# A change to a kernel

A Trainium2 kernel in raw Bass for eight cores. Each change is traced through the code before it is run; then its result is given, and at the end why.

## The inputs

From the reference program:

~~~python
D_MODEL = 1024
BATCH = 8
SEQ = 4096
DEPTH = 2
MEM_LEN = 256
BLOCK = 128
DIFF_HEADS = 8
DIFF_DK = 64
DIFF_DV = 2 * DIFF_DK
SWA_HEADS = 8
SWA_KV_HEADS = 2
SWA_HD = 64
WINDOW = 128
MEM_HEADS = 4
MEM_HD = 128
N_BRANCH = 3
D_FF = 2816
NEG_INF = -1e30
EPS = 1e-6
DIFF_QK_W = DIFF_HEADS * 2 * DIFF_DK
DIFF_V_W = DIFF_HEADS * DIFF_DV
SWA_Q_W = SWA_HEADS * SWA_HD
SWA_KV_W = SWA_KV_HEADS * SWA_HD
MEM_Q_W = MEM_HEADS * MEM_HD
GATE_W = N_BRANCH * D_MODEL
IN_SIZES = [DIFF_QK_W, DIFF_QK_W, DIFF_V_W, SWA_Q_W, SWA_KV_W, SWA_KV_W, MEM_Q_W, GATE_W]
IN_SPLITS = [int(v) for v in np.cumsum(IN_SIZES)[:-1]]
IN_W = int(sum(IN_SIZES))
kernel_name = "hybrid_gated_diffattn_swa_mem_macaron"
def setup_inputs(seed: int = 0) -> dict:
    key = jax.random.key(seed)
    ks = jax.random.split(key, 24)
    L, D, F = DEPTH, D_MODEL, D_FF
    def w(k, shape, fan_in):
        return jax.random.normal(k, shape, jnp.float32) * (fan_in ** -0.5)
    def gain(k, shape):
        return 1.0 + 0.01 * jax.random.normal(k, shape, jnp.float32)
    return {
        "x": jax.random.normal(ks[0], (BATCH, SEQ, D), jnp.float32),
        "mem": jax.random.normal(ks[1], (BATCH, MEM_LEN, D), jnp.float32),
        "ffn1_norm": gain(ks[2], (L, D)),
        "ffn1_wi": w(ks[3], (L, D, 2 * F), D),
        "ffn1_wo": w(ks[4], (L, F, D), F),
        "mix_norm": gain(ks[5], (L, D)),
        "w_in": w(ks[6], (L, D, IN_W), D),
        "diff_lambda": 0.1 * jax.random.normal(ks[7], (L, 4, DIFF_DK), jnp.float32),
        "diff_subnorm": gain(ks[8], (L, DIFF_DV)),
        "swa_sinks": 0.5 * jax.random.normal(ks[9], (L, SWA_HEADS), jnp.float32),
        "mem_norm": gain(ks[10], (L, D)),
        "w_mem_kv": w(ks[11], (L, D, 2 * MEM_Q_W), D),
        "w_br_diff": w(ks[12], (L, DIFF_V_W, D), DIFF_V_W),
        "w_br_swa": w(ks[13], (L, SWA_Q_W, D), SWA_Q_W),
        "w_br_mem": w(ks[14], (L, MEM_Q_W, D), MEM_Q_W),
        "w_out": w(ks[15], (L, D, D), D),
        "ffn2_norm": gain(ks[16], (L, D)),
        "ffn2_wi": w(ks[17], (L, D, 2 * F), D),
        "ffn2_wo": w(ks[18], (L, F, D), F),
        "final_norm": gain(ks[19], (D,)),
    }
~~~

## The kernel

This version passes the check below. Parts that the changes do not touch are left out, as marked.

~~~python
import math
import numpy as np
from contextlib import ExitStack
import concourse.bass as bass
import concourse.mybir as mybir
from concourse.bass_utils import run_bass_kernel_spmd
F32 = mybir.dt.float32
BF16 = mybir.dt.bfloat16
ALU = mybir.AluOpType
AF = mybir.ActivationFunctionType
D = 1024
S = 4096
# ... lines 13 to 18 left out
T = 512
NT = S // T
KC = D // 128
NJ = DFF // 128
NJP = NJ // 2
NEG = -30000.0
# ... lines 25 to 29 left out
TOT = 196608
VS = 130
OR = 129
# ... lines 33 to 35 left out
class Res:
    __slots__ = ("name", "writers", "readers", "base", "dead")
    def __init__(self, name="", base=()):
        self.name = name
        self.writers = []
        self.readers = []
        self.base = list(base)
        self.dead = False
# ... lines 44 to 52 left out
class Rec:
    def __init__(self, nc, stack):
        self.nc = nc
        self.ops = {e: [] for e in ENGS}
        self.esem = {e: stack.enter_context(nc.semaphore("s_" + e)) for e in ENGS if e != "sp"}
# ... lines 58 to 64 left out
    def op(self, eng, fn, reads=(), writes=(), dma=False, over=()):
# ... lines 66 to 112 left out
    def plan(self):
        seen = {e: {} for e in ENGS}
        esem = set(id(s) for s in self.esem.values())
        for o in self.seq:
# ... lines 117 to 124 left out
            for k, (sem, val, d) in want.items():
                if any(x is not d and x.snap.get(k, 0) >= val for _, _, x in want.values()):
                    continue
                o.waits.append((sem, val))
# ... lines 129 to 137 left out
    def emit(self):
# ... lines 139 to 150 left out
        with nc.Block() as block:
            def run(ename):
                def body(eng):
                    for o in self.ops[ename]:
# ... lines 155 to 158 left out
                        ins = o.fn(eng)
                        if o.dma:
                            ins.then_inc(o.tok[0], 16)
                        elif o.needed:
                            ins.then_inc(o.tok[0], 1)
# ... lines 164 to 172 left out
        self.res = res
        self.lo = lo
# ... lines 175 to 177 left out
class Mem:
# ... lines 179 to 183 left out
    def span(self, off, size, mir=None):
        mir = self.mir if mir is None else mir
        lo = TOT - off - size if mir else off
# ... lines 187 to 190 left out
    def alloc(self, off, size, name, mir=None):
        lo, hi = self.span(off, size, mir)
# ... lines 193 to 209 left out
        res = Res(name, base)
# ... lines 211 to 214 left out
    def free(self, *bufs):
        for b in bufs:
            for e in self.live:
                if e[2] is b.res:
                    e[3] = True
        for f in self.on_free:
            f()
class Loader:
    def __init__(self, mem):
        self.mem = mem
        self.q = []
    def add(self, off, size, fn, mir=None, ready=None):
        lo, hi = self.mem.span(off, size, mir)
        self.q.append((lo, hi, fn, ready))
    def pump(self):
        while self.q:
            lo, hi, fn, ready = self.q[0]
# ... lines 232 to 237 left out
def mm_group(ps, pairs, start=True, stop=True, skip=False):
    def fn(e):
        ins = None
        n = len(pairs)
        for i, (l, r) in enumerate(pairs):
            ins = e.matmul(ps, lhsT=l, rhs=r, start=(start and i == 0), stop=(stop and i == n - 1),
                           skip_group_check=skip)
        return ins
    return fn
# ... lines 247 to 252 left out
def _build(nc, stack):
    rec = Rec(nc, stack)
    g = Ctx()
    g.nc, g.rec = nc, rec
    def din(name, shape, dt=F32):
        return nc.dram_tensor(name, list(shape), dt, kind="ExternalInput").ap()
    def scr(name, shape, dt):
        return nc.dram_tensor(name, list(shape), dt, kind="Internal").ap()
# ... lines 261 to 296 left out
    def sb(name, shape, dt):
        return stack.enter_context(nc.sbuf_tensor(name, list(shape), dt))
    g.BIG = sb("BIG", [128, TOT // 2], BF16)
    g.mem = Mem(g.BIG)
    g.wl = Loader(g.mem)
    g.al = Loader(g.mem)
    g.mem.on_free = [g.wl.pump, g.al.pump]
    g.PS = stack.enter_context(nc.psum_tensor("PS", [128, 4096], F32))
    g.psum = [g.PS[:, i * 512:(i + 1) * 512] for i in range(8)]
    g.psr = [Res("ps%d" % i) for i in range(8)]
    g.W = {}
    g.rc = Res("const")
# ... lines 309 to 315 left out
    g.nhalf = g.small[:, 60:64]
    rec.op("dve", lambda e: e.memset(g.nhalf, -0.5), writes=[g.rc])
    g.qpat = sb("qpat_sb", [128, T], BF16)
# ... lines 319 to 344 left out
    rec = g.rec
# ... lines 346 to 362 left out
        mem = g.mem
# ... lines 364 to 377 left out
        g, rec = self.g, self.g.rec
# ... lines 379 to 391 left out
def prologue(g):
    rec, mem, sm = g.rec, g.mem, g.small
    mem.mir = False
# ... lines 395 to 443 left out
    for l in range(DEPTH):
# ... lines 445 to 447 left out
        for a in range(2):
# ... lines 449 to 454 left out
            rec.op("dve", lambda e, x=x, b=b, c=c, km=km: e.scalar_tensor_tensor(out=x.ap, in0=b.f32,
                                                                                 scalar=sm[:, c:c + 1], in1=km.f32,
                                                                                 op0=ALU.mult, op1=ALU.mult),
                   reads=[b.res, r_st, km.res], writes=[x.res])
            rec.op("sp", lambda e, x=x, l=l, a=a: e.dma_start(out=g.MN[l, a * 128:(a + 1) * 128, :], in_=x.ap),
                   reads=[x.res], writes=[g.r_MN[l]], dma=True)
        mem.free(km)
def load_T(g, buf, src, t, r_src, nw, c0=0, nc8=8, n=T):
    assert len(r_src.writers) == nw, (r_src.name, t, len(r_src.writers), nw)
    out = buf.ap[:, c0 * n:(c0 + nc8) * n].rearrange("p (c n) -> p c n", c=nc8)
    g.rec.op("sp", lambda e: e.dma_start(out=out, in_=src, transpose=True) if t is None else
             e.dma_start(out=out, in_=src[t * T:(t + 1) * T, :], transpose=True),
             reads=[r_src], writes=[buf.res], dma=True)
def request_ffn(g, l, which, mir):
    rec, mem = g.rec, g.mem
# ... lines 470 to 472 left out
    for jp in range(NJP):
        off = OFF_FFN["wi"] + 8192 * jp
        def fn(jp=jp, off=off):
            b = mem.alloc(off, 8192, "wi", mir)
            g.W[("wi", key, jp)] = b
            v = b.ap.rearrange("p (c a n) -> p c a n", c=KC, a=2)
# ... lines 479 to 502 left out
def precast_ops(g, l, which):
    rec = g.rec
# ... lines 505 to 507 left out
    for jp in range(NJP):
        g.r_W16[("wi", key, jp)] = Res("W16")
        for a in range(2):
            def fn(jp=jp, a=a):
                dst = g.WI16[key][jp].rearrange("p (c a n) -> p c a n", c=KC, a=2)[:, :, a, :]
                c0 = a * DFF + jp * 256
                rec.op("pool", lambda e: e.dma_start(out=dst, in_=wi_d[:, :, c0:c0 + 256]),
                       writes=[g.r_W16[("wi", key, jp)]], dma=True)
            out.append(fn)
    for jp in range(NJP):
        g.r_W16[("wo", key, jp)] = Res("W16")
# ... lines 519 to 522 left out
        out.append(fn)
    return out
def ffn(g, l, which):
    rec, mem = g.rec, g.mem
# ... lines 527 to 530 left out
    mem.mir = mir
# ... lines 532 to 545 left out
    for t in range(NT):
# ... lines 547 to 551 left out
        for j in range(NJ):
            jp, jj = j // 2, j % 2
            wb = g.W[("wi", key, jp)]
            for part in range(2):
                pi = part * 2 + j % 2
                prs = []
                for c in range(KC):
                    o0 = c * 512 + part * 256 + jj * 128
                    prs.append((wb.ap[:, o0:o0 + 128], xb.ap[:, c * T:(c + 1) * T]))
                rec.op("pe", mm_group(g.psum[pi], prs), reads=[wb.res, xb.res], writes=[g.psr[pi]])
            sj, hj = sa[j % 2], hidb[j]
            rec.op("act", lambda e, j=j, sj=sj: e.activation(out=sj.f32, in_=g.psum[j % 2], func=AF.Silu),
                   reads=[g.psr[j % 2]], writes=[sj.res])
            rec.op("dve", lambda e, j=j, sj=sj, hj=hj: e.tensor_tensor(out=hj.ap, in0=sj.f32, in1=g.psum[2 + j % 2],
                                                                       op=ALU.mult),
# ... lines 567 to 569 left out
            if t == NT - 1 and jj == 1:
                mem.free(wb)
        if t >= NT - 2:
            mem.free(xb)
# ... lines 574 to 585 left out
        for s in range(4):
            b = rb[s]
            for n in range(2):
                pi = 4 + (2 * s + n) % 4
                for j0, j1 in ([(j, j + 1) for j in range(NJ)] if s == 0 and n == 0 else [(0, NJ)]):
                    prs, rd = [], []
                    for j in range(j0, j1):
                        wb = g.W[("wo", key, j // 2)]
                        o0 = (j % 2) * D + n * 512
                        prs.append((hidb[j].ap[:, s * 128:(s + 1) * 128], wb.ap[:, o0:o0 + 512]))
                        rd += [hidb[j].res, wb.res]
                    rec.op("pe", mm_group(g.psum[pi], prs, start=(j0 == 0), stop=(j1 == NJ)), reads=rd,
                           writes=[g.psr[pi]])
                ro = b.f32[:, n * 512:(n + 1) * 512]
                rec.op("dve", lambda e, ro=ro, pi=pi: e.scalar_tensor_tensor(out=ro, in0=g.psum[pi], scalar=0.5, in1=ro,
                                                                             op0=ALU.mult, op1=ALU.add),
# ... lines 602 to 604 left out
            if s + 2 < 4:
                rb.append(ld(s + 2))
# ... lines 607 to 609 left out
            else:
                rec.op("sp", lambda e, r0=r0, b=b: e.dma_start(out=g.R[r0:r0 + 128, :], in_=b.f32), reads=[b.res],
# ... lines 612 to 614 left out
        if t == NT - 1:
            mem.free(*[g.W[("wo", key, jp)] for jp in range(NJP)])
    mem.free(*(hidb + sa + rows.bufs()))
    g.rows = None
def final_rows(g, rows, b, kg, r0):
    rec = g.rec
    last = rows_norm(g, b.f32, b.res, rows, 0, kg, b.f32, b.res)
    def fin():
        last()
        g.rec.outs.append(rec.op("sp", lambda e: e.dma_start(out=g.out[r0:r0 + 128, :], in_=b.f32), reads=[b.res],
# ... lines 625 to 639 left out
def request_mix(g, l):
    rec, mem = g.rec, g.mem
# ... lines 642 to 645 left out
    def wsm():
        b = mem.alloc(O_WSM, KC * SM_W * 2, "wsm", mir)
        g.W[("wsm", l)] = b
        v = b.ap.rearrange("p (c n) -> p c n", c=KC)
# ... lines 650 to 652 left out
    def wkd():
        b = mem.alloc(O_WKD, KC * 256 * 2, "wkd", mir)
        g.W[("wkd", l)] = b
        v = b.ap.rearrange("p (c n) -> p c n", c=KC)
        for kv in range(2):
            for half in range(2):
                o = kv * 128 + half * 64
# ... lines 660 to 667 left out
    g.wl.add(O_WSM, KC * SM_W * 2, wsm, mir)
    g.wl.add(O_WKD, KC * 256 * 2, wkd, mir)
# ... lines 670 to 681 left out
    for t in range(1, NT):
        g.al.add(O_UT + 8192 * (7 - t), 8192, lambda t=t: ut(t), mir,
                 ready=(lambda: len(g.r_XN[NT - 1].writers) == 4 and g.rows is None) if t == 7 else None)
    def wd(h):
        b = mem.alloc(6144 * (7 - h), 6144, "wdiff", mir)
        g.W[("wd", l, h)] = b
        v = b.ap.rearrange("p (a c n) -> p a c n", a=3, c=KC)
        for a in range(3):
            c0 = a * 1024 + h * 128
            rec.op("pool", lambda e, a=a, c0=c0: e.dma_start(out=v[:, a, :, :], in_=wv[:, :, c0:c0 + 128]),
                   writes=[b.res], dma=True)
    for h in range(8):
        g.wl.add(6144 * (7 - h), 6144, lambda h=h: wd(h), mir)
def swa_mem(g, l):
    rec, mem, sm = g.rec, g.mem, g.small
    mir = l == 1
    mem.mir = mir
# ... lines 699 to 719 left out
    mv3 = mv.ap.rearrange("p (b n) -> p b n", n=VS)
# ... lines 721 to 728 left out
    def proj(t):
# ... lines 730 to 733 left out
        def q(cs):
            pi = pjbank()
            ps = g.psum[pi]
            rec.op("pe", mm_group(ps, [(Wsm(c, 3072 + cs * 128), U(c)) for c in range(KC)]),
                   reads=[wsm.res, g.uT[t].res], writes=[g.psr[pi]])
            o = cs * 1024
            rec.op("dve", lambda e: e.tensor_scalar(out=QZ[b].ap[0:64, o:o + T], in0=ps[0:64, :], scalar1=0.125,
                                                    scalar2=None, op0=ALU.mult), reads=[g.psr[pi]], writes=[QZ[b].res])
            rec.op("act", lambda e: e.mul(out=QZ[b].ap[64:128, o + T:o + 2 * T], in_=ps[64:128, :], mul=0.125),
                   reads=[g.psr[pi]], writes=[QZ[b].res])
        def k(kv):
            pi = pjbank()
            ps = g.psum[pi]
            rec.op("pe", mm_group(ps, [(wkd.ap[:, c * 256 + kv * 128:c * 256 + (kv + 1) * 128], U(c)) for c in range(KC)]),
                   reads=[wkd.res, g.uT[t].res], writes=[g.psr[pi]])
            kd = KD[t % 3]
            rec.op("dve", lambda e: e.tensor_copy(out=kd.ap[:, kv * T:(kv + 1) * T], in_=ps), reads=[g.psr[pi]],
                   writes=[kd.res])
        def v():
            pi = pjbank()
            ps = g.psum[pi]
            ub = g.uT[t].ap
            def mm(e):
                ins = None
                for blk in range(4):
                    for c in range(KC):
                        o = c * T + blk * 128
                        ins = e.matmul(ps[:, blk * 128:(blk + 1) * 128], lhsT=ub[:, o:o + 128], rhs=Wsm(c, 3712),
                                       start=(c == 0), stop=(c == KC - 1))
                return ins
            rec.op("pe", mm, reads=[wsm.res, g.uT[t].res], writes=[g.psr[pi]])
            vd = V1[t % 3].ap.rearrange("p (b n) -> p b n", n=V1W)[:, :, 0:64]
            rec.op("dve", lambda e: e.tensor_copy(out=vd, in_=ps.rearrange("p (b n) -> p b n", n=64)),
                   reads=[g.psr[pi]], writes=[V1[t % 3].res])
        def m(hm):
            pi = pjbank()
            ps = g.psum[pi]
            rec.op("pe", mm_group(ps, [(Wsm(c, 3840 + hm * 128), U(c)) for c in range(KC)]),
                   reads=[wsm.res, g.uT[t].res], writes=[g.psr[pi]])
            rec.op("act", lambda e: e.copy(out=QM[b].ap[:, hm * T:(hm + 1) * T], in_=ps), reads=[g.psr[pi]],
                   writes=[QM[b].res])
        for kv in range(2):
            out.append(lambda kv=kv: k(kv))
        out.append(v)
        for cs in range(4):
            out.append(lambda cs=cs: q(cs))
        for hm in range(4):
            out.append(lambda hm=hm: m(hm))
# ... lines 782 to 788 left out
    for hm in range(4):
        pi = pjbank()
        ps = g.psum[pi]
        rec.op("pe", mm_group(ps[:, 0:MEM], [(WM(c, hm * 128, 128), memT.ap[:, c * MEM:(c + 1) * MEM]) for c in range(KC)]),
               reads=[wm[0].res, wm[1].res, memT.res], writes=[g.psr[pi]])
        rec.op("dve", lambda e, hm=hm, ps=ps: e.tensor_copy(out=mk.ap[:, hm * MEM:(hm + 1) * MEM], in_=ps[:, 0:MEM]),
               reads=[g.psr[pi]], writes=[mk.res])
    for mc in range(2):
        pi = pjbank()
        ps = g.psum[pi]
        rec.op("pe", mm_group(ps, [(memT.ap[:, c * MEM + mc * 128:c * MEM + (mc + 1) * 128], WM(c, 512, 512))
                                   for c in range(KC)]),
               reads=[wm[0].res, wm[1].res, memT.res], writes=[g.psr[pi]])
        rec.op("dve", lambda e, mc=mc, ps=ps: e.tensor_copy(out=mv3[:, 4 * mc:4 * mc + 4, 0:128],
                                                            in_=ps.rearrange("p (b n) -> p b n", n=128)),
               reads=[g.psr[pi]], writes=[mv.res])
    mem.free(wm[0], wm[1], memT)
# ... lines 806 to 808 left out
    dens = [(sm[:, 32 + 4 * i:36 + 4 * i], Res("den")) for i in range(2)]
    denm = [(sm[:, 8 + 2 * i:10 + 2 * i], Res("denm")) for i in range(2)]
# ... lines 811 to 817 left out
    def emit_qk(it, i, t):
        b = t % 2
        sb_i = i % 2
        Sb = g.psum[sb_i]
        p = P[i % 4]
        if it[0] == "s":
            _, qb, cs = it
            kv = cs // 2
            n = 4 * t + qb
            ws = (1,) if n == 0 else (0, 1)
            def qk(e):
                ins = None
                first = True
                for hh in range(2):
                    for w in ws:
                        o = cs * 1024 + hh * T + qb * 128
                        ins = e.matmul(Sb[:, hh * 256 + w * 128:hh * 256 + (w + 1) * 128], lhsT=kblk(kv, n - 1 + w),
                                       rhs=QZ[b].ap[:, o:o + 128], start=first, stop=False, skip_group_check=True)
                        first = False
                mb = C_SWAMB + 2 * cs * 256
                if n == 0:
                    for hh in range(2):
                        ins = e.matmul(Sb[:, hh * 256 + 128:hh * 256 + 256], lhsT=g.identb,
                                       rhs=g.cb[:, mb + hh * 256 + 128:mb + hh * 256 + 256], start=False, stop=(hh == 1),
                                       skip_group_check=True)
                else:
                    ins = e.matmul(Sb, lhsT=g.identb, rhs=g.cb[:, mb:mb + 512], start=False, stop=True,
                                   skip_group_check=True)
                return ins
            rd = [QZ[b].res, KD[(n // 4) % 3].res, g.rc]
            if n > 0:
                rd.append(KD[((n - 1) // 4) % 3].res)
# ... lines 850 to 857 left out
        else:
            _, hm, mc = it
            rec.op("pe", mm_group(Sb, [(mk.ap[:, hm * MEM + mc * 128:hm * MEM + (mc + 1) * 128],
# ... lines 861 to 865 left out
    def emit_pv(it, i, t):
        p = P[i % 4]
        if it[0] == "s":
            _, qb, cs = it
            kv = cs // 2
            n = 4 * t + qb
# ... lines 872 to 875 left out
            def pv(e):
                ins = None
                for hh in range(2):
                    r = (cs % 2) * 2 + hh
                    for w in ws:
                        ins = e.matmul(g.psum[bk][:, r * 65:(r + 1) * 65],
                                       lhsT=p.ap[:, hh * 256 + w * 128:hh * 256 + (w + 1) * 128],
                                       rhs=vblk(kv, n - 1 + w), start=(r == 0 and w == ws[0]), stop=(w == 1),
                                       skip_group_check=True)
                return ins
            rd = [p.res, V1[(n // 4) % 3].res]
            if n > 0:
                rd.append(V1[((n - 1) // 4) % 3].res)
            rec.op("pe", pv, reads=rd, writes=[g.psr[bk]])
            if cs % 2 == 1:
# ... lines 891 to 893 left out
                o3 = g.psum[bk][:, 0:260].rearrange("p (h n) -> p h n", n=65)
# ... lines 895 to 897 left out
                o = qb * 512 + h0 * 64
                rec.op("dve", lambda e: e.tensor_tensor(
                    out=osb.ap[:, o:o + 256].rearrange("p (h n) -> p h n", n=64), in0=o3[:, :, 0:64],
                    in1=den[:, 0:4].unsqueeze(2).to_broadcast([128, 4, 64]), op=ALU.mult),
                    reads=[g.psr[bk], r_den], writes=[osb.res])
        else:
# ... lines 904 to 906 left out
            for half in range(2):
                bk = 2 + (nob[0] - 1 + half) % 4
                def pvm(e, half=half, bk=bk):
                    ins = None
                    for q2 in range(2):
                        qb = half * 2 + q2
                        ins = e.matmul(g.psum[bk][:, q2 * OR:(q2 + 1) * OR], lhsT=p.ap[:, qb * 128:(qb + 1) * 128],
                                       rhs=mv.ap[:, (mc * 4 + hm) * VS:(mc * 4 + hm) * VS + OR],
                                       start=(mc == 0 and q2 == 0), stop=(mc == 1), skip_group_check=True)
                    return ins
                rec.op("pe", pvm, reads=[p.res, mv.res], writes=[g.psr[bk]])
                if mc == 1:
                    den, r_den = denm[nden[1] % 2]
                    nden[1] += 1
                    o3 = g.psum[bk][:, 0:2 * OR].rearrange("p (h n) -> p h n", n=OR)
                    rec.op("dve", lambda e, o3=o3, den=den: e.reciprocal(out=den, in_=o3[:, :, 128]), reads=[g.psr[bk]],
                           writes=[r_den])
                    ov = omb.ap.rearrange("p (q n) -> p q n", q=4)[:, half * 2:half * 2 + 2, hm * 128:(hm + 1) * 128]
                    rec.op("dve", lambda e, o3=o3, ov=ov, den=den: e.tensor_tensor(
                        out=ov, in0=o3[:, :, 0:128], in1=den.unsqueeze(2).to_broadcast([128, 2, 128]),
                        op=ALU.mult), reads=[g.psr[bk], r_den], writes=[omb.res])
    for t in range(NT):
        items = [("s", qb, cs) for qb in range(4) for cs in range(4)] + [("m", hm, mc) for hm in range(4) for mc in range(2)]
        fill = proj(t + 1) if t + 1 < NT else []
        nf = len(fill)
        if t == NT - 1:
            mem.free(wsm, wkd)
            att_begin(g, l)
        for i, it in enumerate(items):
            emit_qk(it, nit[0] + i, t)
            while fill and (nf - len(fill)) * 22 <= i * nf:
                fill.pop(0)()
# ... lines 939 to 943 left out
        rec.op("sp", lambda e, r0=r0: e.dma_start(out=g.OS[r0:r0 + T, :].rearrange("(q p) n -> p q n", p=128),
                                                  in_=osb.ap.rearrange("p (q n) -> p q n", q=4)),
               reads=[osb.res], writes=[g.r_OS[t]], dma=True)
        rec.op("sp", lambda e, r0=r0: e.dma_start(out=g.OM[r0:r0 + T, :].rearrange("(q p) n -> p q n", p=128),
                                                  in_=omb.ap.rearrange("p (q n) -> p q n", q=4)),
               reads=[omb.res], writes=[g.r_OM[t]], dma=True)
    mem.free(*(P + KD + V1 + QZ + QM + [mk, mv, osb, omb]))
O_KA = 114688
O_VH = 147456
O_QA = 164096
# ... lines 954 to 961 left out
def ka_init(g, l, kb):
    rec, mem = g.rec, g.mem
    out = []
    for m in range(2):
        b = mem.alloc(O_KA + 16384 * kb + 8192 * m, 8192, "KA")
        lo = 64 * (1 - m)
        rec.op("pool", lambda e, b=b, lo=lo: e.memset(b.ap[lo:lo + 64, :], 0.0), writes=[b.res])
        rec.op("pool", lambda e, b=b, lo=lo: e.dma_start(out=b.ap[lo:lo + 3, :], in_=g.kpat_d[:, :]), writes=[b.res],
               dma=True, over=[b.res])
        out.append(b)
    return out
def att_begin(g, l):
    g.KA = [ka_init(g, l, 0), None]
def diff_attention(g, l):
    rec, mem, sm = g.rec, g.mem, g.small
    mir = l == 1
    mem.mir = mir
    li = 0.8 - 0.6 * math.exp(-0.3 * l)
    g.KA[1] = ka_init(g, l, 1)
    KA = g.KA
    KAr = [[Res("KA", [(w, True) for m in range(2) for w in KA[kb][m].res.writers]) for t in range(NT)] for kb in range(2)]
    Vh = [mem.alloc(O_VH + 8320 * b, 8320, "Vh") for b in range(2)]
    for b in range(2):
        v3 = Vh[b].ap.rearrange("p (k n) -> p k n", n=VS)
        rec.op("pool", lambda e, v3=v3: e.memset(v3[:, :, 128:VS], 1.0), writes=[Vh[b].res])
    Vr = [[Res("Vh", [(w, True) for w in Vh[b].res.writers]) for t in range(NT)] for b in range(2)]
    NQ = 3
    QA = [[mem.alloc(O_QA + 2048 * b + 1024 * m, 1024, "QA") for m in range(2)] for b in range(NQ)]
    for b in range(NQ):
        for m in range(2):
            lo = 64 * (1 - m)
            rec.op("dve", lambda e, b=b, m=m, lo=lo: e.memset(QA[b][m].ap[lo:lo + 64, :], 0.0), writes=[QA[b][m].res])
    Pd = [mem.alloc(O_PD + 2048 * b, 2048, "Pd") for b in range(NPD)]
    Osb = [mem.alloc(O_OSB + 4128 * b, 4128, "Osb") for b in range(2)]
    Ab = mem.alloc(O_A, 4096, "A")
    t0 = mem.alloc(O_T0, 2048, "t0")
    on = [mem.alloc(O_ON + 1024 * b, 1024, "on") for b in range(2)]
    rsb = [mem.alloc(O_RS + 128 * b, 128, "rs") for b in range(2)]
    rec.op("sp", lambda e: e.dma_start(out=g.dgain[:], in_=g.dsub_d[l].partition_broadcast(128)),
           writes=[g.r_dgain], dma=True)
    rec.op("dve", lambda e: e.tensor_scalar(out=g.dgain[:], in0=g.dgain[:], scalar1=1.0 - li, scalar2=None, op0=ALU.mult),
           reads=[g.r_dgain], writes=[g.r_dgain])
    lam = sm[:, l * 4 + 2:l * 4 + 3]
    PJ = 7
    qhead = [None] * NQ
    Sslot = [g.PS[:, 0:1024], g.PS[:, 1024:2048]]
    r_S = [[g.psr[0], g.psr[1]], [g.psr[2], g.psr[3]]]
    def O(r):
        o = (4 + r // 3) * 512 + (r % 3) * OR
        return g.PS[:, o:o + OR]
# ... lines 1012 to 1073 stand in the diff
        for qt in range(NT):
            for kb in range(4 * (qt + 1)):
                steps.append((h, qt, kb))
    HS = 144
    LEAD = 50
    fill = []
    for h in range(8):
        for t in range(NT):
            due = h * HS + 2 * t * (t + 1)
            for i, f in enumerate(pieces(h, t)) if not (h == 0 and t < 3) else ():
                plan = min(h * HS - LEAD + (t * 12 + i) * HS / 96.0, due - 14 + i)
                if i >= 8:
                    hp, tp = (h, t - NQ) if t >= NQ else (h - 1, t - NQ + NT)
                    plan = max(plan, hp * HS + 2 * (tp + 1) * (tp + 2))
# ... lines 1088 to 1094 stand in the diff
    request_merge(g, l)
    request_ffn(g, l, 1, not mir)
    pending = []
    def pv(h, qt, kb, pb):
        hb = h % 2
        j0 = max(kb - 4 * qt, 0)
        for bk in range(3):
            rs_ = [r for r in range(3 * bk, min(3 * bk + 3, 8)) if r // 2 >= j0]
            if not rs_:
                continue
            def mm(e, rs_=rs_):
                ins = None
                for r in rs_:
                    j, m = r // 2, r % 2
                    ins = e.matmul(O(r), lhsT=Pd[pb].ap[:, m * T + j * 128:m * T + (j + 1) * 128],
                                   rhs=Vh[hb].ap[:, kb * VS:kb * VS + OR], start=(kb == 0 and r % 3 == 0),
                                   stop=(kb == 4 * qt + j), skip_group_check=True)
                return ins
            rec.op("pe", mm, reads=[Pd[pb].res, Vr[hb][kb // 4]], writes=[g.psr[4 + bk]])
        dl = kb - 4 * qt
        if dl >= 1:
            evict(dl - 1, nep[0] % 2)
        if dl == 3:
            epilogue(h, qt)
    def evict(bk, eb):
        n = 3 if bk < 2 else 2
        rec.op("dve", lambda e: e.tensor_copy(out=Osb[eb].f32[:, bk * 3 * OR:(bk * 3 + n) * OR],
                                              in_=g.psum[4 + bk][:, 0:n * OR]),
               reads=[g.psr[4 + bk]], writes=[Osb[eb].res])
    nep = [0]
    def epilogue(h, qt):
# ... lines 1126 to 1133 left out
        def e1():
            rec.op("dve", lambda e: e.reciprocal(out=r8[:, 0:8], in_=O3[:, :, 128]), reads=[Osb[eb].res], writes=[r_rs])
            rec.op("dve", lambda e: e.tensor_scalar(out=rl[:, :, 1], in0=rl[:, :, 1], scalar1=lam, scalar2=None,
                                                    op0=ALU.mult), reads=[r_rs, g.r_sm], writes=[r_rs])
            rec.op("dve", lambda e: e.tensor_tensor(out=A3, in0=O3[:, :, 0:128],
                                                    in1=r8[:, 0:8].unsqueeze(2).to_broadcast([128, 8, 128]), op=ALU.mult),
                   reads=[Osb[eb].res, r_rs], writes=[Ab.res])
        def e2():
            rec.op("dve", lambda e: e.tensor_tensor(out=t03, in0=A4[:, :, 0, :], in1=A4[:, :, 1, :], op=ALU.add),
                   reads=[Ab.res], writes=[t0.res])
            rec.op("pool", lambda e: e.tensor_tensor(out=Ab.f32[:, 0:512], in0=t0.f32, in1=t0.f32, op=ALU.mult),
                   reads=[t0.res], writes=[Ab.res])
        def e3():
            rec.op("dve", lambda e: e.reduce_sum(out=r8[:, 8:12], in_=A3[:, 0:4, :], axis=mybir.AxisListType.X),
                   reads=[Ab.res], writes=[r_rs])
            rec.op("pool", lambda e: e.tensor_scalar(out=r8[:, 8:12], in0=r8[:, 8:12], scalar1=1.0 / 128, scalar2=EPS,
                                                     op0=ALU.mult, op1=ALU.add), reads=[r_rs], writes=[r_rs])
            rec.op("pool", lambda e: e.tensor_tensor(out=r8[:, 12:16], in0=r8[:, 8:12], in1=g.nhalf, op=ALU.pow),
                   reads=[r_rs, g.rc], writes=[r_rs])
        def e4(js):
            for j in js:
                rec.op("dve", lambda e, j=j: e.scalar_tensor_tensor(
                    out=on[eb].ap[:, j * 128:(j + 1) * 128], in0=t0.f32[:, j * 128:(j + 1) * 128],
                    scalar=r8[:, 12 + j:13 + j], in1=g.dgain[:], op0=ALU.mult, op1=ALU.mult),
                    reads=[t0.res, r_rs, g.r_dgain], writes=[on[eb].res])
            if js[-1] == 3:
                r0 = qt * T
                rec.op("sp", lambda e: e.dma_start(
                    out=g.OD[r0:r0 + T, h * 128:(h + 1) * 128].rearrange("(j p) n -> p j n", p=128),
                    in_=on[eb].ap.rearrange("p (j n) -> p j n", j=4)), reads=[on[eb].res], writes=[g.r_OD[qt]], dma=True)
        pending.append((nst[0] + 1, e1))
        pending.append((nst[0] + 2, e2))
        pending.append((nst[0] + 4, e3))
        pending.append((nst[0] + 6, lambda: e4((0, 1))))
        pending.append((nst[0] + 7, lambda: e4((2, 3))))
    nst = [0]
    queue = []
    for i, (h, qt, kb) in enumerate(steps):
        nst[0] = i
        while fill and fill[0][1] <= i:
            fill.pop(0)[4]()
        hb = h % 2
        sl = i % 2
        pb = i % NPD
        qb = (h * NT + qt) % NQ
        dl = kb - 4 * qt
        c0 = 128 * dl if dl > 0 else 0
        def qk(e):
            ins = None
            for m in range(2):
                Sb = Sslot[sl][:, m * T:(m + 1) * T]
                ins = e.matmul(Sb[:, c0:T], lhsT=KA[hb][m].ap[:, kb * 128:(kb + 1) * 128], rhs=QA[qb][m].ap[:, c0:T],
                               start=True, stop=(dl < 0), skip_group_check=True)
                if dl >= 0:
                    ins = e.matmul(Sb[:, c0:c0 + 128], lhsT=g.identb, rhs=g.tri, start=False, stop=True,
                                   skip_group_check=True)
            return ins
        rec.op("pe", mk_qk(KA, QA, Sslot, g, hb, sl, qb, kb, dl, c0),
               reads=[KAr[hb][kb // 4], QA[qb][0].res, QA[qb][1].res, g.rc], writes=r_S[sl])
        bias = 2.0 ** (-(h + 1)) * 128.0 * dl
        rec.op("act", lambda e, pb=pb, c0=c0, bias=bias, sl=sl: e.activation(
            out=Pd[pb].ap.rearrange("p (m n) -> p m n", m=2)[:, :, c0:T],
            in_=Sslot[sl].rearrange("p (m n) -> p m n", m=2)[:, :, c0:T], func=AF.Exp, bias=bias),
            reads=r_S[sl], writes=[Pd[pb].res])
        while pending and pending[0][0] <= i:
            pending.pop(0)[1]()
        if fill and fill[0][0] <= i:
            fill.pop(0)[4]()
        if pre and (npre - len(pre)) * (6 * HS) <= i * npre:
            pre.pop(0)()
        queue.append((h, qt, kb, pb))
        if len(queue) > LAG:
            pv(*queue.pop(0))
    while queue:
        nst[0] += 1
        pv(*queue.pop(0))
    while pending:
# ... lines 1211 to 1216 stand in the diff
                KA[kb][m].res.readers += KAr[kb][t].readers
                KA[kb][m].res.writers += KAr[kb][t].writers
    for b in range(2):
        for t in range(NT):
            Vh[b].res.readers += Vr[b][t].readers
            Vh[b].res.writers += Vr[b][t].writers
    mem.free(*(KA[0] + KA[1] + Vh + [q for qq in QA for q in qq] + Pd + Osb + [Ab, t0] + on + rsb))
def mk_qk(KA, QA, Sslot, g, hb, sl, qb, kb, dl, c0):
    def qk(e):
        ins = None
        for m in range(2):
            Sb = Sslot[sl][:, m * T:(m + 1) * T]
            ins = e.matmul(Sb[:, c0:T], lhsT=KA[hb][m].ap[:, kb * 128:(kb + 1) * 128], rhs=QA[qb][m].ap[:, c0:T],
                           start=True, stop=(dl < 0), skip_group_check=True)
            if dl >= 0:
                ins = e.matmul(Sb[:, c0:c0 + 128], lhsT=g.identb, rhs=g.tri, start=False, stop=True,
                               skip_group_check=True)
        return ins
    return qk
O_BR = (81920, 86016, 73728, 77824, 65536, 69632, 106496, 110592)
O_M2WO = 90112
O_U = (49152, 114688)
O_ODT = (57344, 122880)
O_OSMT = (188416, 131072)
O_MG = 139264
O_SG = 147456
O_M = 159744
OFF_M2 = {"rt": (165888, 169984, 174080, 184320), "junk": 178176, "xr": (180224, 182272)}
def request_merge(g, l):
    rec, mem = g.rec, g.mem
    mir = l == 1
    wv = g.w_in[l].rearrange("(c p) n -> p c n", p=128)
    def wg(oc):
        b = mem.alloc(6144 * (7 - oc), 6144, "wg", mir)
        g.W[("wg", l, oc)] = b
        v = b.ap.rearrange("p (a c n) -> p a c n", a=3, c=KC)
# ... lines 1253 to 1290 left out
    g.al.add(O_ODT[0], 8192, od0, mir, ready=lambda: len(g.r_OD[0].writers) == 8 and not g.r_OD[0].readers)
    g.al.add(O_U[0], 8192, u0, mir)
def merge(g, l):
    rec, mem = g.rec, g.mem
    mir = l == 1
    mem.mir = mir
# ... lines 1297 to 1301 left out
    def lo(b, t):
        load_T(g, mos[b], g.OS, t, g.r_OS[t], 1, 0, 4)
        load_T(g, mos[b], g.OM, t, g.r_OM[t], 1, 4, 4)
    lo(0, 0)
# ... lines 1306 to 1314 left out
    def gates(t, oc):
# ... lines 1316 to 1318 left out
        for br in range(3):
            s = sg[nsg[0] % 6]
            nsg[0] += 1
            out.append(s)
            rec.op("pe", mm_group(g.psum[br], [(w.ap[:, br * 1024 + c * 128:br * 1024 + (c + 1) * 128],
                                                mu[b].ap[:, c * T:(c + 1) * T]) for c in range(KC)]),
                   reads=[w.res, mu[b].res], writes=[g.psr[br]])
            rec.op("act", lambda e, br=br, s=s: e.activation(out=s.f32, in_=g.psum[br], func=AF.Sigmoid),
                   reads=[g.psr[br]], writes=[s.res])
        return out
    def branches(t, oc, sgs):
        b = t % 2
        w = g.W[("br", l, oc)]
        for br, k0, nk, src, o in ((0, 0, 8, mod[b], 0), (1, 8, 4, mos[b], 0), (2, 12, 4, mos[b], 4)):
            rec.op("pe", mm_group(g.psum[3 + br], [(w.ap[:, (k0 + k) * 128:(k0 + k + 1) * 128],
                                                    src.ap[:, (o + k) * T:(o + k + 1) * T]) for k in range(nk)]),
                   reads=[w.res, src.res], writes=[g.psr[3 + br]])
        for br in range(3):
            rec.op("dve", lambda e, br=br: e.tensor_tensor(out=mm_[br].f32, in0=g.psum[3 + br], in1=sgs[br].f32,
                                                           op=ALU.mult),
# ... lines 1339 to 1344 left out
    for t in range(NT):
        b = t % 2
        lastt = t == NT - 1
        if t + 1 < NT:
# ... lines 1349 to 1351 left out
            lo(nb, t + 1)
        rb = [rows.load(g.R[t * T + s * 128:t * T + (s + 1) * 128, :], [g.r_R[t][s]]) for s in range(2)]
        sgs = pre
        for oc in range(KC):
            branches(t, oc, sgs)
            if lastt:
                mem.free(g.W[("br", l, oc)], g.W[("wg", l, oc)])
            if oc + 1 < KC:
# ... lines 1360 to 1362 left out
        if t == NT - 2:
            mem.free(mu[0], mod[0], mos[0])
# ... lines 1365 to 1370 left out
        for s in range(4):
            if s + 2 < 4:
                rb.append(rows.load(g.R[t * T + (s + 2) * 128:t * T + (s + 3) * 128, :], [g.r_R[t][s + 2]]))
            bf = rb[s]
            for n in range(2):
                pi = 6 + n
                rec.op("pe", mm_group(g.psum[pi], [(mg[k].ap[:, s * 128:(s + 1) * 128],
# ... lines 1378 to 1380 left out
                rec.op("dve", lambda e, ro=ro, pi=pi: e.tensor_tensor(out=ro, in0=g.psum[pi], in1=ro, op=ALU.add),
# ... lines 1382 to 1385 left out
            rec.op("sp", lambda e, r0=r0, bf=bf: e.dma_start(out=g.R[r0:r0 + 128, :], in_=bf.f32), reads=[bf.res],
# ... lines 1387 to 1389 left out
    mem.free(*([mu[1], mod[1], mos[1], wob] + mg + sg + mm_ + rows.bufs()))
    g.rows = None
def make_consts():
# ... lines 1393 to 1397 left out
    for h in range(8):
        sl = 2.0 ** (-(h + 1))
        prev = np.where(j > i, -sl * (i + 128 - j), NEG)
        cur = np.where(j <= i, -sl * (i - j), NEG)
        c[:, C_SWAMB + h * 256: C_SWAMB + h * 256 + 128] = prev
        c[:, C_SWAMB + h * 256 + 128: C_SWAMB + (h + 1) * 256] = cur
    il = np.arange(T)
    qpat = np.stack([-(il - il % 2), -(il % 2), np.ones(T)]).astype(np.float32)
    ks = np.arange(S)
    kpat = np.stack([np.ones(S), np.ones(S), ks % 128]).astype(np.float32)
    return c, qpat, kpat
def make_in_maps(inp):
# ... lines 1410 to 1422 left out
    shared["cf32"], shared["qpat"], shared["kpat"] = make_consts()
    maps = []
    for b in range(NB):
# ... lines 1426 to 1428 left out
        maps.append(m)
# ... lines 1430 to 1432 left out
    res = run_bass_kernel_spmd(nc, make_in_maps(inp), core_ids=list(range(NB)))
    return np.stack([np.asarray(r["out"]) for r in res.results], axis=0).astype(np.float32)
~~~

## The check

Each version is built for the chip and then run in the instruction-level simulator with its race detector on. The run must end, and the outputs must be finite and agree with the reference within bounds. A version can fail by a data race, a semaphore race, a deadlock, NaN or inf, wrong values, a read of memory that it has not written, or a refusal by the build. The simulator fills memory that was never written with NaN and refuses most reads of bytes that still belong to an earlier tile. The race detector takes semaphore waits and drains, with what follows from them, as order. Queue order serves between TensorE's matmuls and transposes, except in the row-tile case below; on another engine it does not order a compute instruction's write after an earlier compute instruction's read, whatever the distance. It also counts as data races, when nothing orders them, two engines on one PSUM bank and 32-partition quadrant, reads included; two matmuls from different row tiles of one tiling mode into one bank and quadrant; and two Pool instructions in which different Q7 cores both read or both write the same 16 partitions, the cores being counted from each operand's start partition. A wait on an engine's compute instruction covers its earlier compute instructions. Most reads of SBUF or PSUM bytes last written under another tensor's name are refused, padding included.

## Change 1, to the kernel above

~~~diff
--- before.py
+++ after.py
@@ -1012,62 +1012,80 @@
     def wd(h, a, c):
         o = a * 1024 + c * 128
         return g.W[("wd", l, h)].ap[:, o:o + 128]
-    def pieces(h, t, pis=(PJ, PJ, PJ)):
+    HB = 256
+    r_half = [Res("pjh0", [(x, True) for x in g.psr[PJ].writers + g.psr[PJ].readers]),
+              Res("pjh1", [(x, True) for x in g.psr[PJ].writers + g.psr[PJ].readers])]
+    nhalf = [0]
+    def half():
+        k = nhalf[0] % 2
+        nhalf[0] += 1
+        return g.psum[PJ][:, k * HB:(k + 1) * HB], r_half[k]
+    def pieces(h, t):
         kb = h % 2
         qb = (h * NT + t) % NQ
         u = g.uT[t]
         w = g.W[("wd", l, h)]
         out = []
-        def kq(a, p):
-            pi = pis[a]
-            ps = g.psum[pi]
-            rec.op("pe", mm_group(ps, [(wd(h, a, c), u.ap[:, c * T:(c + 1) * T]) for c in (2 * p, 2 * p + 1)],
-                                  start=(p == 0), stop=(p == 3)), reads=[w.res, u.res], writes=[g.psr[pi]])
-            if p < 3:
+        cur = [None]
+        def kq(a, hf, p):
+            if p == 0:
+                cur[0] = half()
+            ps, r_ps = cur[0]
+            rec.op("pe", mm_group(ps, [(wd(h, a, c), u.ap[:, c * T + hf * HB:c * T + (hf + 1) * HB])
+                                       for c in range(4 * p, 4 * p + 4)], start=(p == 0), stop=(p == 1), skip=True),
+                   reads=[w.res, u.res], writes=[r_ps])
+            if p == 0:
                 return
+            o = hf * HB
             if a == 1:
                 for m in range(2):
                     rec.op("dve", lambda e, m=m: e.tensor_copy(
-                        out=KA[kb][m].ap[64 * m:64 * m + 64, t * T:(t + 1) * T], in_=ps[64 * m:64 * m + 64, :]),
-                        reads=[g.psr[pi]], writes=[KAr[kb][t]])
-            else:
-                if qhead[qb] != h:
-                    qhead[qb] = h
-                    for m in range(2):
-                        lo = 64 * (1 - m)
-                        rec.op("dve", lambda e, m=m, lo=lo: e.tensor_scalar(
-                            out=QA[qb][m].ap[lo:lo + 3, :], in0=g.qpat[lo:lo + 3, :], scalar1=2.0 ** (-(h + 1)),
-                            scalar2=None, op0=ALU.mult), reads=[g.rc], writes=[QA[qb][m].res], over=[QA[qb][m].res])
+                        out=KA[kb][m].ap[64 * m:64 * m + 64, t * T + o:t * T + o + HB], in_=ps[64 * m:64 * m + 64, :]),
+                        reads=[r_ps], writes=[KAr[kb][t]])
+                return
+            if qhead[qb] != h:
+                qhead[qb] = h
                 for m in range(2):
-                    rec.op("dve", lambda e, m=m: e.tensor_scalar(out=QA[qb][m].ap[64 * m:64 * m + 64, :],
-                                                                 in0=ps[64 * m:64 * m + 64, :], scalar1=0.125,
-                                                                 scalar2=None, op0=ALU.mult),
-                           reads=[g.psr[pi]], writes=[QA[qb][m].res])
+                    lo = 64 * (1 - m)
+                    rec.op("dve", lambda e, m=m, lo=lo: e.tensor_scalar(
+                        out=QA[qb][m].ap[lo:lo + 3, :], in0=g.qpat[lo:lo + 3, :], scalar1=2.0 ** (-(h + 1)),
+                        scalar2=None, op0=ALU.mult), reads=[g.rc], writes=[QA[qb][m].res], over=[QA[qb][m].res])
+            for m in range(2):
+                rec.op("dve", lambda e, m=m: e.tensor_scalar(out=QA[qb][m].ap[64 * m:64 * m + 64, o:o + HB],
+                                                             in0=ps[64 * m:64 * m + 64, :], scalar1=0.125,
+                                                             scalar2=None, op0=ALU.mult),
+                       reads=[r_ps], writes=[QA[qb][m].res])
+            if hf == 1:
                 if h == 7:
                     mem.free(u)
                 if t == 7:
                     mem.free(w)
-        def vp(p):
-            pi = pis[2]
-            ps = g.psum[pi]
-            blk = p
+        def vp(hf, p):
+            if p == 0:
+                cur[0] = half()
+            ps, r_ps = cur[0]
+            blk = 2 * hf + p
             def mm(e):
                 ins = None
                 for c in range(KC):
-                    ins = e.matmul(ps[:, blk * 128:(blk + 1) * 128], lhsT=u.ap[:, c * T + blk * 128:c * T + (blk + 1) * 128],
+                    ins = e.matmul(ps[:, p * 128:(p + 1) * 128], lhsT=u.ap[:, c * T + blk * 128:c * T + (blk + 1) * 128],
                                    rhs=wd(h, 2, c), start=(c == 0), stop=(c == KC - 1), skip_group_check=True)
                 return ins
-            rec.op("pe", mm, reads=[w.res, u.res], writes=[g.psr[pi]])
-            if p == 3:
-                dst = Vh[kb].ap.rearrange("p (k n) -> p k n", n=VS)[:, 4 * t:4 * t + 4, 0:128]
+            rec.op("pe", mm, reads=[w.res, u.res], writes=[r_ps])
+            if p == 1:
+                b0 = 4 * t + 2 * hf
+                dst = Vh[kb].ap.rearrange("p (k n) -> p k n", n=VS)[:, b0:b0 + 2, 0:128]
                 rec.op("dve", lambda e: e.tensor_copy(out=dst, in_=ps.rearrange("p (k n) -> p k n", n=128)),
-                       reads=[g.psr[pi]], writes=[Vr[kb][t]])
-        for p in range(4):
-            out.append(lambda p=p: kq(1, p))
-        for p in range(4):
-            out.append(lambda p=p: vp(p))
-        for p in range(4):
-            out.append(lambda p=p: kq(0, p))
+                       reads=[r_ps], writes=[Vr[kb][t]])
+        for hf in range(2):
+            for p in range(2):
+                out.append(lambda hf=hf, p=p: kq(1, hf, p))
+        for hf in range(2):
+            for p in range(2):
+                out.append(lambda hf=hf, p=p: vp(hf, p))
+        for hf in range(2):
+            for p in range(2):
+                out.append(lambda hf=hf, p=p: kq(0, hf, p))
         return out
     steps = []
     for h in range(8):
@@ -1088,7 +1106,7 @@
                 fill.append((plan, due, h, t, f))
     n0 = 0
     for t in range(3):
-        for f in pieces(0, t, ((3 * t) % 4, (3 * t + 1) % 4, (3 * t + 2) % 4)):
+        for f in pieces(0, t):
             f()
     pre = precast_ops(g, l, 1) + (precast_ops(g, l + 1, 0) if l + 1 < DEPTH else [])
     npre = len(pre)
@@ -1211,6 +1229,9 @@
         pending.pop(0)[1]()
     for b in KA[0] + KA[1]:
         pass
+    for r in r_half:
+        g.psr[PJ].readers += r.readers
+        g.psr[PJ].writers += r.writers
     for kb in range(2):
         for m in range(2):
             for t in range(NT):
~~~

### Trace

1. The hunks, in order.
- Hunk 1, head: adds `HB = 256`, two resources `r_half` ("pjh0", "pjh1") and `half()`, which alternates between columns 0:256 and 256:512 of `g.psum[PJ]`, with `PJ = 7`. The `pis` argument of `pieces` goes.
- Hunk 1, `kq`: takes `hf` and `p` in 0..1, with four `c` per piece and a 256-column output. The matmul writes `r_ps` in place of `g.psr[pi]`. The copies into `KA` and `QA` are 256 wide. The frees move under `hf == 1`.
- Hunk 1, `vp`: two 128-column blocks per half, and a copy of two blocks into `Vh`.
- Hunk 1, list: still 12 pieces, ordered K, V, Q.
- Hunk 2: the prologue for `h = 0`, `t < 3` moves from banks 0 to 3 to the halves of bank 7.
- Hunk 3: the readers and writers of `r_half` are appended to `g.psr[PJ]` after the loop.

2. Geometry. `g.psum[7]` is `g.PS[:, 3584:4096]`, 512 fp32 values, 2048 bytes per partition. The Trainium skill, "PSUM — Partial Sum Buffer", gives a bank as 2 KiB. Half 0 is bytes 0 to 1023 and half 1 is bytes 1024 to 2047 of that one bank. Every matmul has a 128-column `lhsT`, so it writes all four quadrants of bank 7. The `O(r)` regions use banks `4 + r // 3` = 4, 5, 6 and `Sslot` uses banks 0 to 3, so the other users in this function stay off bank 7.

3. Indices. For `kq` with `hf = 1`, `p = 1`, `c = 7`, the rhs is `u.ap[:, 3840:4096]`; an 8192-byte bf16 buffer holds 4096 elements, so the slice ends at the edge. The `KA` destination for `t = 7`, `hf = 1` is 3840:4096, inside 8192 bytes. The `QA` destination `o:o + HB` ends at 512, which is 1024 bytes. In `vp`, `blk` runs 0..3 and `b0 + 2` reaches 32 at `t = 7`, `hf = 1`; 32 × 130 × 2 = 8320 bytes, the size of `Vh`. The piece count stays 12, and Q pieces stay at `i >= 8`, matching `if i >= 8:` in the planner. All bounds hold.

4. First trip, `pieces(0, 0)`, run directly by `f()` with nothing between the pieces.
- Piece 0: `half()` gives k = 0. PE op A writes half 0, `c` 0..3, `start=True`.
- Piece 1: PE op B writes half 0, `c` 4..7, `stop=True`. DVE ops C0 and C1 copy `ps[0:64, :]` and `ps[64:128, :]` with `reads=[r_ps]`, that is pjh0.
- Piece 2: `half()` gives k = 1. PE op D writes half 1 with `reads=[w.res, u.res], writes=[r_ps]`, now pjh1.
- Piece 3: PE op E finishes half 1, and DVE ops F0 and F1 read it under pjh1.
- Piece 4: `vp(0, 0)`, k = 0, PE op G writes half 0 under pjh0, whose readers are C0 and C1.

5. Does anything order D against C0 and C1? C0 and C1 follow B through pjh0. D names three resources. `w.res` was written by the Pool DMAs in `wd`, and `u.res` by the load of `uT`; neither is touched by C0 or C1, which write `KAr[kb][t]`. pjh1 has as its base `g.psr[PJ].writers + g.psr[PJ].readers`, a list taken before any piece is recorded, so it holds only operations from before `pieces`. No resource of D leads to C0 or C1, so D is not behind them. In the other direction, C0 depends on B through pjh0 and on the base of `KAr`; D and E come later than B on TensorE, so a wait on B does not cover them. The body of `Rec.op` is left out; the printed `reads` and `writes` lists are the only link between operations that it is given. In the passing version the next group carried `writes=[g.psr[pi]]`, the resource that the copies read, or went to another bank in the prologue. That link has gone with the split.

6. What the unordered pair touches. D and E are TensorE writes to bank 7, quadrants 0 to 3. C0 is a VectorE read of bank 7, quadrants 0 and 1, and C1 of quadrants 2 and 3. The columns are disjoint, 256:512 against 0:256. The same Trainium skill page states that a different address in the same bank and quadrant still collides, and that the guard must be by bank and quadrant. The check counts two engines on one bank and quadrant as a data race, and it judges by semaphore order, so the timing of the run does not remove it. This is a race in the first four pieces of layer 0's `diff_attention`.

7. Later trips. G waits for C0 and C1 through pjh0, but nothing links it to F0 and F1, which read half 1 of the same bank. Each tile calls `half()` six times, so every tile begins at k = 0 and the pattern repeats. In a middle trip, such as `h = 3`, `t = 4`, the pieces are spread among the steps and a score or `pv` wait on a later DVE operation may cover some pairs by chance. The last trip, `h = 7`, `t = 7`, has the same resource lists. The prologue has no such operations in between.

8. Can a `start=True` clear the bits of an open group? A start clears the written-bits of the whole bank. Within one tile the order is half 0 start, half 0 stop, half 1 start, half 1 stop, so each group closes before the next opens, and clearing leaves the data in place. In `vp`, block `p = 1` starts after block `p = 0` has stopped. Across tiles, the order of `fill` after the append is left out. The passing code accumulates four pieces in bank 7 alone, so an interleaved group from another tile would have broken it; with the same plan values the pieces keep their order. The `cur` list is per `pieces` call and `ps` is bound inside each call. No wrong sum follows from the printed lines.

9. Frees and hand-over. `mem.free(u)` and `mem.free(w)` now run after `kq(0, 1, 1)`, piece 11, the last reader of both, as before. At entry, both bases carry the earlier users of bank 7, so A and D follow them. At exit, hunk 3 adds both halves to `g.psr[7]` before `merge` writes bank `6 + n`. The `qhead` block runs at `kq(0, 0, 1)`, piece 9, still under the `i >= 8` guard. All dependencies point to operations recorded earlier, so no wait cycle is formed.

10. Build. Outputs of 256 and 128 fp32 columns stay within the bank, DVE reads start at partitions 0 and 64 with one PSUM input, and no memory is added.

11. Weighing. The bounds, accumulation flags, frees and operands close. The one fault is the TensorE write to half 1 of bank 7 with no order against the VectorE read of half 0, first met at D against C0 in the prologue. It follows from the resource lists on every schedule and comes before any output is compared. The forecast is a data race by PSUM bank conflict.

Verdict before the run: it fails with a data race (chance of passing: 4 in 100).

### Result

The version failed with a data race.

~~~text
PsumBankConflict: PSUM bank conflict (core 0): DVE READ(PS) and the earlier PE WRITE(PS) both use PSUM bank 7, partitions 0-31, and nothing orders them: the earlier instruction is PE instruction #6644 and engine DVE is only synchronized with PE instructions through #6636.
Prior Instruction I-7461 :  PE Matmult out=[dt.float32@PS_set+3840:[[4096, 128], [1, 256]]] in=[dt.bfloat16@BIG_set+57088:[[98304, 128], [1, 256]], dt.bfloat16@BIG_set+23424:[[98304, 128], [1, 128]]] start_tensor_calc=False stop_tensor_calc=True tile_size=(128, 128) tile_position=(0, 0)  update:S[s_pe]++1
Current Instruction I-76122 : DVE TensorCopy out=[dt.bfloat16@BIG_set+57344:[[98304, 64], [1, 256]]] in=[dt.float32@PS_set+3584:[[4096, 64], [1, 256]]]  update:S[s_dve]++1
~~~

## Why change 1 failed

Another version passed the same check. Against the failing version (the hunks that bear on the fault; 3 others are left out):

~~~diff
--- before.py
+++ after.py
@@ -1012,37 +1013,33 @@
     def wd(h, a, c):
         o = a * 1024 + c * 128
         return g.W[("wd", l, h)].ap[:, o:o + 128]
-    HB = 256
-    r_half = [Res("pjh0", [(x, True) for x in g.psr[PJ].writers + g.psr[PJ].readers]),
-              Res("pjh1", [(x, True) for x in g.psr[PJ].writers + g.psr[PJ].readers])]
-    nhalf = [0]
-    def half():
-        k = nhalf[0] % 2
-        nhalf[0] += 1
-        return g.psum[PJ][:, k * HB:(k + 1) * HB], r_half[k]
-    def pieces(h, t):
+    def pieces(h, t, pis=(PJ, PJ, PJ)):
         kb = h % 2
         qb = (h * NT + t) % NQ
         u = g.uT[t]
         w = g.W[("wd", l, h)]
         out = []
-        cur = [None]
-        def kq(a, hf, p):
-            if p == 0:
-                cur[0] = half()
-            ps, r_ps = cur[0]
-            rec.op("pe", mm_group(ps, [(wd(h, a, c), u.ap[:, c * T + hf * HB:c * T + (hf + 1) * HB])
-                                       for c in range(4 * p, 4 * p + 4)], start=(p == 0), stop=(p == 1), skip=True),
-                   reads=[w.res, u.res], writes=[r_ps])
-            if p == 0:
-                return
-            o = hf * HB
-            if a == 1:
-                for m in range(2):
-                    rec.op("dve", lambda e, m=m: e.tensor_copy(
-                        out=KA[kb][m].ap[64 * m:64 * m + 64, t * T + o:t * T + o + HB], in_=ps[64 * m:64 * m + 64, :]),
-                        reads=[r_ps], writes=[KAr[kb][t]])
-                return
+        def unit(a, mms, drain, skip):
+            pi = pis[a]
+            cut = [round(len(mms) * i / NPC + 0.001) for i in range(NPC + 1)]
+            def piece(i):
+                part = mms[cut[i]:cut[i + 1]]
+                def mm(e):
+                    ins = None
+                    for o, l, r, st, sp in part:
+                        ins = e.matmul(g.psum[pi][:, o:o + r.shape[-1]], lhsT=l, rhs=r, start=st, stop=sp,
+                                       skip_group_check=skip)
+                    return ins
+                rec.op("pe", mm, reads=[w.res, u.res], writes=[g.psr[pi]])
+                if i == NPC - 1:
+                    drain(g.psum[pi], pi)
+            return [lambda i=i: piece(i) for i in range(NPC)]
+        def k_out(ps, pi):
+            for m in range(2):
+                rec.op("dve", lambda e, m=m: e.tensor_copy(
+                    out=KA[kb][m].ap[64 * m:64 * m + 64, t * T:(t + 1) * T], in_=ps[64 * m:64 * m + 64, :]),
+                    reads=[g.psr[pi]], writes=[KAr[kb][t]])
+        def q_out(ps, pi):
             if qhead[qb] != h:
                 qhead[qb] = h
                 for m in range(2):
@@ -1051,41 +1048,25 @@
                         out=QA[qb][m].ap[lo:lo + 3, :], in0=g.qpat[lo:lo + 3, :], scalar1=2.0 ** (-(h + 1)),
                         scalar2=None, op0=ALU.mult), reads=[g.rc], writes=[QA[qb][m].res], over=[QA[qb][m].res])
             for m in range(2):
-                rec.op("dve", lambda e, m=m: e.tensor_scalar(out=QA[qb][m].ap[64 * m:64 * m + 64, o:o + HB],
+                rec.op("dve", lambda e, m=m: e.tensor_scalar(out=QA[qb][m].ap[64 * m:64 * m + 64, :],
                                                              in0=ps[64 * m:64 * m + 64, :], scalar1=0.125,
                                                              scalar2=None, op0=ALU.mult),
-                       reads=[r_ps], writes=[QA[qb][m].res])
-            if hf == 1:
-                if h == 7:
-                    mem.free(u)
-                if t == 7:
-                    mem.free(w)
-        def vp(hf, p):
-            if p == 0:
-                cur[0] = half()
-            ps, r_ps = cur[0]
-            blk = 2 * hf + p
-            def mm(e):
-                ins = None
-                for c in range(KC):
-                    ins = e.matmul(ps[:, p * 128:(p + 1) * 128], lhsT=u.ap[:, c * T + blk * 128:c * T + (blk + 1) * 128],
-                                   rhs=wd(h, 2, c), start=(c == 0), stop=(c == KC - 1), skip_group_check=True)
-                return ins
-            rec.op("pe", mm, reads=[w.res, u.res], writes=[r_ps])
-            if p == 1:
-                b0 = 4 * t + 2 * hf
-                dst = Vh[kb].ap.rearrange("p (k n) -> p k n", n=VS)[:, b0:b0 + 2, 0:128]
-                rec.op("dve", lambda e: e.tensor_copy(out=dst, in_=ps.rearrange("p (k n) -> p k n", n=128)),
-                       reads=[r_ps], writes=[Vr[kb][t]])
-        for hf in range(2):
-            for p in range(2):
-                out.append(lambda hf=hf, p=p: kq(1, hf, p))
-        for hf in range(2):
-            for p in range(2):
-                out.append(lambda hf=hf, p=p: vp(hf, p))
-        for hf in range(2):
-            for p in range(2):
-                out.append(lambda hf=hf, p=p: kq(0, hf, p))
+                       reads=[g.psr[pi]], writes=[QA[qb][m].res])
+            if h == 7:
+                mem.free(u)
+            if t == 7:
+                mem.free(w)
+        def v_out(ps, pi):
+            dst = Vh[kb].ap.rearrange("p (k n) -> p k n", n=VS)[:, 4 * t:4 * t + 4, 0:128]
+            rec.op("dve", lambda e: e.tensor_copy(out=dst, in_=ps.rearrange("p (k n) -> p k n", n=128)),
+                   reads=[g.psr[pi]], writes=[Vr[kb][t]])
+        def kq_mm(a):
+            return [(0, wd(h, a, c), u.ap[:, c * T:(c + 1) * T], c == 0, c == KC - 1) for c in range(KC)]
+        v_mm = [(b * 128, u.ap[:, c * T + b * 128:c * T + (b + 1) * 128], wd(h, 2, c), c == 0, c == KC - 1)
+                for b in range(4) for c in range(KC)]
+        out += unit(1, kq_mm(1), k_out, False)
+        out += unit(2, v_mm, v_out, True)
+        out += unit(0, kq_mm(0), q_out, False)
         return out
     steps = []
     for h in range(8):
@@ -1094,19 +1075,21 @@
                 steps.append((h, qt, kb))
     HS = 144
     LEAD = 50
+    idle = [0]
     fill = []
     for h in range(8):
         for t in range(NT):
             due = h * HS + 2 * t * (t + 1)
             for i, f in enumerate(pieces(h, t)) if not (h == 0 and t < 3) else ():
-                plan = min(h * HS - LEAD + (t * 12 + i) * HS / 96.0, due - 14 + i)
-                if i >= 8:
+                un, k = i // NPC, i % NPC
+                plan = h * HS - LEAD + (t * 3 + un) * (NPC + 1) + k
+                if un == 2:
                     hp, tp = (h, t - NQ) if t >= NQ else (h - 1, t - NQ + NT)
                     plan = max(plan, hp * HS + 2 * (tp + 1) * (tp + 2))
-                fill.append((plan, due, h, t, f))
+                fill.append((plan, due, k, t, f))
     n0 = 0
     for t in range(3):
-        for f in pieces(0, t):
+        for f in pieces(0, t, ((3 * t) % 4, (3 * t + 1) % 4, (3 * t + 2) % 4)):
             f()
     pre = precast_ops(g, l, 1) + (precast_ops(g, l + 1, 0) if l + 1 < DEPTH else [])
     npre = len(pre)
@@ -1229,9 +1216,6 @@
         pending.pop(0)[1]()
     for b in KA[0] + KA[1]:
         pass
-    for r in r_half:
-        g.psr[PJ].readers += r.readers
-        g.psr[PJ].writers += r.writers
     for kb in range(2):
         for m in range(2):
             for t in range(NT):
~~~

The rule comes from the message and from the Trainium skill, "PSUM — Partial Sum Buffer", which agree: two engines on one bank and quadrant need semaphore order, even at disjoint columns.

`half()` returns two column ranges of bank 7, each under its own resource in `r_half`. I-76122 reads PS+3584, half 0, into BIG+57344 (`O_KA` 114688 / 2): the `m = 0` copy of `kq(1, 0, 1)` at `h = 0`, `t = 0`. I-7461 writes PS+3840, half 1, with weights at 23424 = 6144 × 7 / 2 + 1024 + 7 × 128: the last matmul of `kq(1, 1, 1)`. The copy has `reads=[r_ps]` on pjh0 and waits only through #6636. The matmuls carry `writes=[r_ps]` on pjh1 and do not wait for the copy. The gap of 8 up to #6644 is likely the 4 + 4 matmuls of half 1.

The repair drops `r_half`. `unit` uses `writes=[g.psr[pi]]` and the drains use `reads=[g.psr[pi]]`, one resource per bank, which also protected these copies in the original kernel. The prologue again spreads over banks 0 to 3. This cures the fault.

By the skill page, a chip raises `PSUM_COLLISION` and mostly returns wrong read data when such accesses overlap in time (not run on a chip).

The trace in hindsight. Steps 5 and 6 decided it: no shared resource links the half 1 matmuls to C0, and both touch bank 7, quadrant 0. One detail differs from the message. Step 11 says "first met at D against C0"; the message names the last matmul of E, I-7461, against C0. Step 6 had listed D and E together, so the cause holds. The message confirms what step 5 assumed of the left-out `Rec.op`: DVE is synchronized only through #6636. Step 7's wait of G on C0 and C1 rested on the same left-out body. Step 8 is false where it says that the order of `fill` after the append is left out: hunk 2 prints those lines, 1088 to 1091, with no sort among them, and the loop takes `fill.pop(0)`, so the pieces run in the order of the appends. Its conclusion that no group is interleaved therefore follows from the printed code; the run stopped before that was tested.

To carry over. When a change splits one PSUM bank into column ranges with separate dependency resources, check that each matmul into one range is ordered against the VectorE reads of the other range; the guard has to be by bank and quadrant, not by address.
